# A change to a kernel

A Trainium2 kernel in Tile. Each change is traced through the code before it is run; then its result is given, and at the end why.

## The inputs

From the reference program:

~~~python
D_MODEL = 1024
BATCH = 1
SEQ = 256
DEPTH = 2
CHUNK = 64
EPS = 1e-6
ROPE_BASE = 10000.0
RET_HEADS = 4
RET_DIM = 128
RET_VDIM = 128
ATT_HEADS = 8
ATT_DIM = 64
ATT_LEFT_CHUNKS = 8
REL_CLIP = 128
REL_SIZE = CHUNK - 1 + REL_CLIP + 1
SB_HEADS = 16
SB_DIM = 64
SB_BLOCK = 128
N_EXPERTS = 16
N_GROUPS = 4
TOP_K = 2
D_EXPERT = 512
N_EVEN = (DEPTH + 1) // 2
N_ODD = DEPTH // 2
RET_W = RET_HEADS * RET_DIM
RET_VW = RET_HEADS * RET_VDIM
ATT_W = ATT_HEADS * ATT_DIM
EVEN_IN = 2 * RET_W + 2 * RET_VW + 3 * ATT_W
EVEN_MIX = RET_VW + ATT_W
EVEN_SPLITS = (RET_W, 2 * RET_W, 2 * RET_W + RET_VW, 2 * RET_W + 2 * RET_VW,
               2 * RET_W + 2 * RET_VW + ATT_W, 2 * RET_W + 2 * RET_VW + 2 * ATT_W)
SB_W = SB_HEADS * SB_DIM
ODD_IN = 3 * SB_W
HEAD_DIM = 64
ROPE_DIM = HEAD_DIM // 4
ROPE_THETA = 500000.0
Q_BLOCK = 128
FOX_HEADS = D_MODEL // (2 * HEAD_DIM)
NSA_HEADS = D_MODEL // (2 * HEAD_DIM)
NSA_KV_GROUPS = 2
NSA_HPG = NSA_HEADS // NSA_KV_GROUPS
def setup_inputs(seed=0):
    out = dict(first_inputs(seed))
    for name, value in second_inputs(seed + 1).items():
        if name != "x":
            out[name + "_2"] = value
    return out
def setup_inputs(seed=0):
    import zlib
    import numpy as np
    out = dict(_drawn_inputs(seed))
    spreads = {}
    factors = {'att_q_norm_g': 8.0,
     'att_k_norm_g': 3.837,
     'ev_cmp_pos_k_2': 29.431,
     'ev_cmp_pos_v_2': 4.089,
     'od_lambda_2': 8.0,
     'od_subln_g_2': 64.0,
     'att_rel_bias': 3.241}
    for name, (base, spread) in spreads.items():
        noise = np.random.default_rng([zlib.crc32(name.encode()), seed]).standard_normal(out[name].shape)
        drawn = base * np.exp(spread * noise) if base else spread * noise
        out[name] = __import__('jax').numpy.asarray(drawn.astype(out[name].dtype))
    for name, factor in factors.items():
        out[name] = (out[name] * factor).astype(out[name].dtype)
    return out
~~~

## The kernel

This version passes the check below. Parts that the changes do not touch are left out, as marked.

~~~python
import math
from collections import deque
from contextlib import ExitStack, contextmanager
import numpy as np
import concourse.bass as bass
import concourse.tile as tile
from concourse import mybir
from concourse._compat import with_exitstack
F32 = mybir.dt.float32
F32R = mybir.dt.float32r
BF16 = mybir.dt.bfloat16
I32 = mybir.dt.int32
# ... lines 13 to 16 left out
DRAM = bass.MemoryType.DRAM
P = 128
D = 1024
S = 256
# ... lines 21 to 29 left out
FIRST = 2
# ... lines 31 to 34 left out
NE = 16
# ... lines 36 to 46 left out
def _pack(parts):
# ... lines 48 to 55 left out
    return np.ascontiguousarray(np.concatenate(cols, axis=1)), offs
def shape_constants():
    i = np.arange(P)
    r, q = i[:, None], i[None, :]
    qpos = i[:, None] + 128 * np.arange(2)[None, :]
    cmpm = np.where(16 * np.arange(16)[None, None, :] + 31 <= qpos[:, :, None], 0.0, NEG)
    cmpm[:, :, 15] = NEG
    inv2 = (500000.0 ** (-np.arange(0, 16, 2, dtype=np.float64) / 16)).astype(np.float32)
    keep, ko = _pack([
        ("ident", np.eye(P)),
        ("inv2", np.tile(inv2[None, :], (P, 1))),
        ("ones", np.ones((P, P))),
        ("before", np.tile(np.concatenate([np.arange(4)[None, :] > np.arange(4)[:, None],
                                           np.arange(4)[None, :] < np.arange(4)[:, None]], axis=1).reshape(1, 32), (P, 1))),
# ... lines 70 to 76 stand in the diff
    ])
    masks, _ = _pack([
        ("causal", np.where(q <= r, 0.0, NEG)),
        ("stick", np.where(r < q, 0.0, NEG)),
        ("chunk", np.where(q // 64 <= r // 64, 0.0, NEG)),
        ("lexc", r < q),
    ])
    sums, _ = _pack([
        ("nlinc", -1.0 * (r <= q)),
        ("nones", -np.ones((P, P))),
        ("nuinc", -1.0 * (r >= q)),
    ])
    t = np.arange(S)
    ret = np.zeros((P, 4, 256))
# ... lines 91 to 99 left out
    idx = np.clip(255 - u, -63, 128) + 63
    hot = (np.arange(192)[:, None] == idx[None, :]).astype(np.float32)
# ... lines 102 to 108 left out
class Net:
    def __init__(self, ctx, tc, I, C, ko, fo):
        self.tc, self.nc, self.I, self.C = tc, tc.nc, I, C
# ... lines 112 to 114 left out
        self.gp = en(tc.tile_pool(name="gp", bufs=1))
        self.ring = en(tc.tile_pool(name="ring", bufs=RING))
        self.hl = en(tc.tile_pool(name="hl", bufs=HL))
        self.sp = en(tc.tile_pool(name="sp", bufs=2))
        self.htp = en(tc.tile_pool(name="ht", bufs=1))
        self.turn, self.nload = [self.ring] * RING, 0
        self.ps = en(tc.tile_pool(name="ps", bufs=8, space=PSUM))
        self.dram = en(tc.tile_pool(name="dram", bufs=1, space=DRAM))
# ... lines 123 to 127 left out
    def shared(self, name):
        with self.tc.tile_pool(name=name, bufs=SHARED, reuse_waits="tile") as self.xr:
# ... lines 130 to 151 left out
    def bank(self, shape, name="bk", dt=F32):
        t = self.ps.tile([P, 512], dt, tag="bk", name=name)
        n = int(np.prod(shape[1:]))
        v = t[:, :n]
        if len(shape) == 3:
            v = v.rearrange("p (a b) -> p a b", a=shape[1])
        elif len(shape) == 4:
            v = v.rearrange("p (a b c) -> p a b c", a=shape[1], b=shape[2])
        return v[: shape[0]]
# ... lines 161 to 164 left out
        ps = self.bank([P, 4, P], name="warm")
# ... lines 166 to 169 left out
    def copy(self, out, in_):
        self.flip ^= 1
        if self.flip:
            self.nc.scalar.copy(out, in_)
        else:
            self.nc.vector.tensor_copy(out, in_)
    def split(self, src, hi, lo):
        self.nc.scalar.copy(hi, src)
        self.nc.vector.tensor_tensor(lo, src, hi.bitcast(F32), op=ALU.subtract)
    def load(self, src):
        if len(src.shape) == 4:
            raw = self.slot([P, src.shape[2], src.shape[3]])
            for g in range(2):
                self.nc.sync.dma_start(raw[64 * g:64 * g + 64], src[g])
            return raw
        return self.fetch(self.slot([P, src.shape[0] // P, src.shape[1]]), src)
    def slot(self, shape):
# ... lines 187 to 194 stand in the diff
        a, b = src.shape[1:]
        w = self.hl.tile([P, 2, a, b], F32R, tag="w", name="hl")
        pin(self.nc.scalar.copy(w[:, 0], src))
        pin(self.nc.vector.tensor_tensor(w[:, 1], src, w[:, 0].bitcast(F32), op=ALU.subtract))
# ... lines 199 to 203 left out
    def plan_rows(self, W, ks=None):
# ... lines 205 to 214 left out
    def plan_out(self, W, order=None, halves=()):
# ... lines 216 to 225 left out
    def plan_ffn(self, l):
        def raw(w, f):
# ... lines 228 to 230 left out
            sl = (slice(None), slice(b, b + 1)) if w == "ffn_wd_2" else \
# ... lines 232 to 244 left out
        I = self.I
# ... lines 246 to 288 left out
    def split_ahead(self, n):
        if self.hold:
            n = 1 if n > AHEAD else self.pre
        while len(self.split_units) < n and self.stream and self.stream[0] is not None \
                and (self.live < HL or not self.split_units):
            W, key, src, sl = self.stream.popleft()
# ... lines 295 to 298 left out
    def prefetch(self, n):
        for e in list(self.stream)[:n]:
            if e is None:
                return
            W, key, src, sl = e
# ... lines 304 to 323 left out
    def mm3(self, out, lt, rt, start, stop, pinned=False):
        (lh, ll), (rh, rl) = lt, rt
        mm = self.nc.tensor.matmul
        pin = self.tc.keep_in_program_order if pinned else lambda i: i
        pin(mm(out, lh, rh, start=start, stop=False))
        pin(mm(out, lh, rl, start=False, stop=False))
        pin(mm(out, ll, rh, start=False, stop=stop))
# ... lines 331 to 345 left out
    def step(self, w):
# ... lines 347 to 381 left out
    def lin_rows(self, hT, W, evac):
# ... lines 383 to 386 left out
        for t in range(2):
            ps = self.bank([P, n], name="lin")
            for k0 in range(0, nk, ku):
# ... lines 390 to 392 left out
                for k in range(k0, k0 + ku):
                    sl = (slice(None), k, slice(128 * t, 128 * t + 128))
# ... lines 395 to 421 left out
    def mean_square(self, src, t, out=None):
# ... lines 423 to 436 left out
        ps = self.bank([P, 4, P], name="tr")
# ... lines 438 to 440 left out
    def norm_cols(self, ps, hT, t, k0, A=None, B=None, both=False):
        nc = self.nc
        V, Sc = nc.vector, nc.scalar
        sl = (slice(None), slice(k0, k0 + 4), slice(128 * t, 128 * t + 128))
# ... lines 445 to 450 left out
            f = self.sp.tile([P, 4, P], F32, tag="e1", name="hTf")
# ... lines 452 to 463 left out
        f = self.sp.tile([P, 4, P], F32, tag="e1", name="hTf")
# ... lines 465 to 473 left out
        V.tensor_tensor(lo, f, hi.bitcast(F32), op=ALU.subtract)
    def norm_tile(self, src, ts, xn, tx, hT, t, A=None, B=None):
# ... lines 476 to 479 left out
    def norm_T(self, src, A, B=None, hT=None):
        xn = self.sp.tile([P, 2, D], F32, tag="xn", name="xn", bufs=1)
        hT = hT or self.hT_tiles()
# ... lines 483 to 495 left out
    def norm_raw(self, ap, A, hT=None, after=None, warm=0):
        rs = ap.tile([P, 2], F32, name="rs")
        hT = hT or self.hT_tiles()
# ... lines 499 to 513 left out
        ps = self.bank([P, S], name="rsb")
# ... lines 515 to 518 left out
        self.nc.scalar.activation(R, ps, AF.Copy, scale=scale)
# ... lines 520 to 526 left out
    def rows_T(self, rows, oT, k0, n, t, scale=None):
# ... lines 528 to 530 left out
        ps = self.bank([P, n, P], name="trr")
        for k in range(n):
            self.tr(ps[:, k, :], rows[:, 128 * k:128 * k + 128])
        sl = (slice(None), slice(k0, k0 + n), slice(128 * t, 128 * t + 128))
# ... lines 535 to 543 left out
        nc, I = self.nc, self.I
# ... lines 545 to 551 left out
        self.tok = self.gp.tile([P, 2], BF16, name="tok")
# ... lines 553 to 562 left out
        cc = self.sp.tile([8, P], F32, tag="gt", name="cc")
# ... lines 564 to 570 left out
        I = self.I
        v = self.sp.tile([P, P], F32, tag="e2", name="v1")
# ... lines 573 to 577 left out
        ps = self.bank([P, P], name="vt")
# ... lines 579 to 581 left out
        nc, I = self.nc, self.I
# ... lines 583 to 588 left out
        nc.vector.tensor_copy(self.tok, self.k("tok"))
# ... lines 590 to 609 left out
        mk = self.sp.tile([P, 4 * P], F32, tag="e2", name="mk")
# ... lines 611 to 618 left out
        self.modc, self.moda, self.gate = [], [], {}
# ... lines 620 to 633 left out
        nc, I = self.nc, self.I
        for l, w, half in [self.ada_todo.popleft() for _ in range(n)]:
            if w in (2, 5) and half == 0:
                self.gate[l, w] = self.sp.tile([P, D], F32, tag="gate", name="gate")
# ... lines 638 to 640 left out
                row = self.sp.tile([P, 512], F32, tag="gt", name="adarow")
# ... lines 642 to 656 left out
                row = self.sp.tile([P, 512], F32, tag="gt", name="adarow")
# ... lines 658 to 687 left out
    def out_start(self, oT, W, ks, parts, order=None):
# ... lines 689 to 735 left out
                tmp = self.sp.tile([P, 512], F32, tag="gt" if t else "e2", name="gt2")
# ... lines 737 to 741 left out
    def post_norm(self, ps, t, gbc, rs=None, out=None):
# ... lines 743 to 750 left out
            tmp.append(self.sp.tile([P, 512], F32, tag="e2", name="gt2"))
# ... lines 752 to 764 left out
        g = self.sp.tile([P, D], F32, tag="gate", name="gain")
# ... lines 766 to 770 left out
    def add_mask(self, ps, mask, stop=True):
# ... lines 772 to 774 left out
        pin = self.tc.keep_in_program_order
        ps = [self.bank([P, 384], name="sc") for _ in qk]
# ... lines 777 to 780 left out
    def att_rows(self, ap, ps, more=None, mask=None, scale=1.0, tag=""):
# ... lines 782 to 792 left out
        for t, sl in ((0, slice(0, 128)), (1, slice(128, 384))):
# ... lines 794 to 796 left out
    def p_T(self, ap, p, bufs=2):
        ps = self.bank([P, 384], name="pT")
# ... lines 799 to 805 left out
        mm = self.nc.tensor.matmul
# ... lines 807 to 809 left out
    def weights_rows(self, ap, ps, more=None, mask=None, gate=None):
        V = self.nc.vector
# ... lines 812 to 815 left out
        for t, cs in ((0, slice(0, 128)), (1, slice(128, 384))):
# ... lines 817 to 826 left out
    def rel_setup(self, ap):
        nc, I = self.nc, self.I
        hot = self.sp.tile([96, 2, 384], F32, tag="xn", name="hot", bufs=1)
# ... lines 830 to 833 left out
        pt = self.bank([96, 2, 8], name="rbT")
        for a in range(2):
            self.tr(pt[:, a, :], rb[:, 96 * a:96 * a + 96])
        rbT = self.sp.tile([96, 2, 8], F32, tag="gt", name="rbT")
# ... lines 838 to 841 left out
        ext = self.sp.tile([8, 384], F32, tag="gt", name="rbE")
# ... lines 843 to 845 left out
    def mixer0(self):
        nc, I = self.nc, self.I
        W = I["even_w_in"][0]
        fo = self.fo
        with self.phase("m0") as ap:
            oT = ap.tile([P, KD, S], F32R, name="oTh"), ap.tile([P, KD, S], F32R, name="oTl")
            ft = self.room()[:, 0:self.C["first"].shape[1]]
# ... lines 853 to 859 left out
            xn = self.sp.tile([P, 2, D], F32, tag="xn", name="xn", bufs=1)
# ... lines 861 to 891 left out
                    t1 = self.sp.tile([P, 4, 2, 64], F32, tag="e1", name="e1")
                    t2 = self.sp.tile([P, 4, 2, 64], F32, tag="e2", name="e2")
# ... lines 894 to 909 left out
                    sq = self.sp.tile([P, 512], F32, tag="e1", name="e1")
                    nc.scalar.activation(sq, ps, AF.Square)
                    ss = self.sp.tile([P, 8], F32, tag="ss8", name="ss8")
# ... lines 913 to 916 left out
                    qn = self.sp.tile([P, 8, 64], F32, tag="e2", name="e2")
# ... lines 918 to 930 left out
            def begun():
                ps = {}
                def half(c, k0, units, done):
                    for t in range(2):
                        if (c, t) not in ps:
                            ps[c, t] = self.bank([P, 512], name="lin")
                        for j in range(2):
                            wh, wl = units[j]
                            for k in range(2):
                                kk = k0 + 2 * j + k
                                sl = (slice(None), kk, slice(128 * t, 128 * t + 128))
# ... lines 942 to 978 left out
            def ret_out(h):
                sl = slice(128 * h, 128 * h + 128)
# ... lines 981 to 984 left out
                sq = self.sp.tile([P, 512], F32, tag="e1", name="e1")
# ... lines 986 to 989 left out
                g = self.sp.tile([P, 4, 128], F32, tag="e2", name="e2")
# ... lines 991 to 1034 left out
        V = nc.vector
# ... lines 1036 to 1040 left out
        ps = self.bank([P, 4, 4], name="abp")
# ... lines 1042 to 1047 left out
        rwa = self.sp.tile([P, KD, NE], F32, tag="gt", name="rwa")
        self.rwp = self.sp.tile([P, KD, 2, NE], F32R, tag="e1", name="rwp")
        V.tensor_tensor(rwa, self.rw, A.unsqueeze(2).to_broadcast([P, KD, NE]), op=ALU.mult)
        hi, lo = self.rwp[:, :, 0, :], self.rwp[:, :, 1, :]
        self.tc.keep_in_program_order(nc.scalar.copy(hi, rwa))
        V.tensor_tensor(lo, rwa, hi.bitcast(F32), op=ALU.subtract)
        rwb = self.sp.tile([P, KD, NE], F32, tag="gt", name="rwb")
        V.tensor_tensor(rwb, self.rw, B.unsqueeze(2).to_broadcast([P, KD, NE]), op=ALU.mult)
# ... lines 1056 to 1059 left out
    def moe(self, l):
        nc, I, tc = self.nc, self.I, self.tc
        V = nc.vector
        mm = nc.tensor.matmul
        A, B = self.scale_shift(l, 1)
        with self.phase(f"moe{l}", MOE_RING, True) as mp:
# ... lines 1066 to 1068 left out
            pin = tc.keep_in_program_order
            rbias = self.rbias
            gate = self.gate[l, 5]
            slots = self.k("slots")
            kept = self.sp.tile([P, 4, 256], F32R, tag="gate", name="kept")
            xn = self.sp.tile([P, 2, D], F32, tag="xn", name="xn", bufs=1)
# ... lines 1075 to 1082 stand in the diff
                for k in range(KD):
                    for i in range(2):
                        mm(ps, rwp[:, k, :, :].rearrange("p a e -> p (a e)"), hT[i][:, k, 128 * t:128 * t + 128],
                           start=k + i == 0, stop=k + i == KD)
                lg[t] = self.sp.tile([2 * NE, P], F32, tag="gt", name="lg")
                nc.scalar.copy(lg[t], ps)
            def scored(t):
                pl = self.bank([P, NE], name="rlT")
                mm(pl, lg[t], self.fold, start=True, stop=True)
                V.scalar_tensor_tensor(sc[:, t, :], pl, rs[t], rb, op0=ALU.mult, op1=ALU.add)
            def parts(t):
                for c in range(2):
                    sl = (slice(None), t, slice(512 * c, 512 * c + 512))
                    hi, lo = (e[sl].rearrange("p (k q) -> p k q", k=4) for e in (xh, xl))
# ... lines 1097 to 1107 stand in the diff
                self.warm(WARM[t])
            for t in range(2):
                scored(t)
# ... lines 1111 to 1117 stand in the diff
                c = self.sp.tile([P, n, 4, 8], F32, tag="gt", name=nm + "c")
                own = val.unsqueeze(3).to_broadcast([P, n, 4, 4])
                other = val.unsqueeze(2).to_broadcast([P, n, 4, 4])
                V.tensor_tensor(c[:, :, :, 0:4], other, own, op=ALU.is_gt)
                V.tensor_tensor(c[:, :, :, 4:8], other, own, op=ALU.is_ge)
                m = self.k("before").rearrange("p (a b) -> p a b", a=4).unsqueeze(1).to_broadcast([P, n, 4, 8])
                V.tensor_tensor(c, c, m, op=ALU.mult)
                r = mp.tile([P, n, 4], F32, name=nm + "r")
                V.tensor_reduce(r, c, axis=AX.X, op=ALU.add)
                return r
            sel4 = sel.rearrange("p t (g e) -> p (t g) e", e=4)
            pair = mp.tile([P, 8, 6], F32, name="pair")
# ... lines 1130 to 1146 left out
            rk = mp.tile([P, 2, 16], F32, name="rk")
# ... lines 1148 to 1152 left out
            cnt = mp.tile([1, 8], F32, name="cnt")
            V.tensor_reduce(cnt, pc.rearrange("p (a b) -> p a b", b=2), axis=AX.X, op=ALU.max)
            V.tensor_scalar(cnt[:, 0:FIRST], cnt[:, 0:FIRST], 32.0, None, op0=ALU.add)
            V.tensor_reduce(cnt[:, 0:1], cnt, axis=AX.X, op=ALU.max)
            cnti = mp.tile([1, 8], I32, name="cnti")
            V.tensor_copy(cnti, cnt)
            cs = mp.tile([P, 2, 16], F32, name="cs")
            V.tensor_tensor(cs, sc, pick, op=ALU.mult)
            den = mp.tile([P, 2], F32, name="den")
            V.tensor_reduce(den, cs, axis=AX.X, op=ALU.add)
            V.reciprocal(den, den)
            V.tensor_tensor(cs, cs, den.unsqueeze(2).to_broadcast([P, 2, 16]), op=ALU.mult)
# ... lines 1165 to 1183 stand in the diff
                for b0 in range(k0, k1, 2):
                    ph = self.bank([P, 2, 256], name="ph")
                    for b in range(2):
                        for i, (t, xx) in enumerate(((0, xh), (0, xl), (1, xh), (1, xl))):
                            pin(mm(ph[:, b, :], xx[:, t, 128 * (b0 + b):128 * (b0 + b) + 128], oneh[t],
                                   start=i == 0, stop=i == 3))
                    for b in range(2):
                        k = b0 + b
# ... lines 1192 to 1204 stand in the diff
                                            op=ALU.is_equal)
                        ones_of.append(o)
            def indices():
# ... lines 1208 to 1231 stand in the diff
                        o = out[:, 4:8, :]
                        V.tensor_tensor(o, pt, self.ab[:, 0, b, :].unsqueeze(2).to_broadcast([P, 4, n]), op=ALU.mult)
                        V.tensor_tensor(o, o, self.ab[:, 1, b, :].unsqueeze(2).to_broadcast([P, 4, n]), op=ALU.add)
                        continue
# ... lines 1236 to 1263 stand in the diff
                pg = self.bank([P, 512], name="pg")
                pu = self.bank([P, 512], name="pu")
                for w, pp in ((W[0], pg), (W[1], pu)):
                    for k in range(KD):
                        if p == 0 and w is W[0] and k == 4:
                            gather(4, 8)
                        for j in range(2):
                            pin(mm(pp[64 * j:64 * j + 64, :], hg[0][:, p % 2, k, 64 * j:64 * j + 64], w[j][k // 4][:, k % 4, :],
                                   start=k == 0, stop=k == KD - 1, tile_position=(0, 64 * j)))
                if between:
                    between()
                if p == 0:
                    indices()
# ... lines 1277 to 1300 stand in the diff
                V.tensor_copy(out, pt)
            def scatter(py, t, c, Sm, eh, el):
                mm(py, Sm, eh, start=True, stop=False)
                mm(py, Sm, el, start=False, stop=True)
                xs = self.x[:, t, 512 * c:512 * c + 512]
                V.tensor_tensor(xs, xs, py, op=ALU.add)
            def down(W, hidT, Sm, ws, last=False):
                eo = self.htp.tile([P, 4, 512], F32R, tag="hThi", name="eo")
                po = [self.bank([P, 512], name="po") for c in range(2)]
                for k0 in (0, 2):
                    for c in range(2):
                        for k in range(k0, k0 + 2):
                            for j in range(2):
                                pin(mm(po[c][64 * j:64 * j + 64, :], hidT[:, k, 64 * j:64 * j + 64],
# ... lines 1315 to 1321 left out
                for c in range(2):
                    cs = slice(512 * c, 512 * c + 512)
                    of = self.sp.tile([P, 512], F32, tag="gt", name="of")
                    V.scalar_tensor_tensor(of, po[c], ws, gate[:, cs], op0=ALU.mult, op1=ALU.mult)
                    if last and c:
                        back(1)
                    nc.scalar.copy(eh[c], of)
                    lo = V.tensor_tensor(el[c], of, eh[c].bitcast(F32), op=ALU.subtract)
                    if last:
                        pin(lo)
                    if last and c == 0:
                        self.table("natural_log_exp_and_others")
                self.pending = back
                if last:
                    back(3)
# ... lines 1337 to 1355 stand in the diff
                src = hd.rearrange("p (b q k) -> p b k q", b=2, k=2)
                for k in range(4):
                    self.tr(pt[:, k, :], src[:, k // 2, k % 2, :])
                nc.scalar.activation(hidT, pt[:, :, 0:64], AF.Silu)
                V.tensor_tensor(hidT, hidT, pt[:, :, 64:128], op=ALU.mult)
                return Sm, ws
            def more_down(W, hidT, Sm, ws):
                po = self.bank([P, 512], name="po")
                for k in range(4):
                    for i in range(4):
                        j, c = i % 2, i // 2
                        mm(po[32 * i:32 * i + 32, :], hidT[:, k, 32 * j:32 * j + 32],
                           W[2][j][k // 2][:, k % 2, 512 * c:512 * c + 512], start=k == 0, stop=k == 3,
                           tile_position=(0, 32 * i))
                of = self.sp.tile([P, 512], F32, tag="gt", name="of")
                for c in range(2):
                    h = slice(64 * c, 64 * c + 64)
                    V.scalar_tensor_tensor(of[h, :], po[h, :], ws[h, :], gate[h, 512 * c:512 * c + 512], op0=ALU.mult,
                                           op1=ALU.mult)
                eh, el = (self.sp.tile([P, 512], F32R, tag="e1", name="eoa") for i in range(2))
                self.split(of, eh, el)
                for c in range(2):
                    h = slice(64 * c, 64 * c + 64)
# ... lines 1379 to 1443 stand in the diff
                if p < FIRST:
                    down(W, *up(p, W))
                    continue
                count = nc.values_load(cnti[0:1, p:p + 1], min_val=0, max_val=S, engines=engines)
# ... lines 1448 to 1454 stand in the diff
    def mixer1(self):
        nc, I = self.nc, self.I
        W = I["odd_w_in"][0]
        V, Sc = nc.vector, nc.scalar
        mm = nc.tensor.matmul
        with self.phase("m1", 1) as ap:
            oT = ap.tile([P, KD, S], F32R, name="oTh"), ap.tile([P, KD, S], F32R, name="oTl")
# ... lines 1462 to 1473 left out
            us = self.sp.tile([P, 5, 384], F32R, tag="xn", name="us", bufs=1)
# ... lines 1475 to 1491 left out
                    u = self.sp.tile([P, 384], F32, tag="e1", name="u")
# ... lines 1493 to 1518 left out
            pin = self.tc.keep_in_program_order
            first = self.sp.tile([P, 2, P], F32, tag="e2", name="sums")
# ... lines 1521 to 1535 left out
    def rope_setup(self):
        nc = self.nc
        V = nc.vector
        with self.tc.tile_pool(name="rp", bufs=1) as rp:
# ... lines 1540 to 1570 left out
        V, G = self.nc.vector, self.nc.gpsimd
        cos, sin = (a[:, t, :].unsqueeze(1).to_broadcast([P, nh, 8]) for a in self.trig)
        x1, x2 = view[:, :, 0:8], view[:, :, 8:16]
        a = self.sp.tile([P, 4, nh, 8], F32, tag="e2", name="rope")
# ... lines 1575 to 1580 left out
    def mixer2(self):
        nc, I = self.nc, self.I
        V, Sc, G = nc.vector, nc.scalar, nc.gpsimd
        mm = nc.tensor.matmul
        W = I["ev_w_in_2"][0]
        with self.phase("m2") as ap:
# ... lines 1587 to 1607 left out
            def rows(c0, n, more=None):
                def evac(t, ps):
                    self.scaled(R[:, t, c0 - 1536:c0 - 1536 + n], ps, rs[:, t:t + 1])
                    if more is not None:
                        more(t)
                return self.lin_rows(hT, W[:, c0:c0 + n], evac)
# ... lines 1614 to 1637 left out
                qs = self.sp.tile([P, 4, 2, 64], F32, tag="gt", name="qs")
# ... lines 1639 to 1653 left out
            def forget():
# ... lines 1655 to 1664 left out
                pg = self.bank([72, S], name="fall")
# ... lines 1666 to 1671 left out
            def compressed():
# ... lines 1673 to 1683 left out
                for i, (nm, c0) in enumerate((("k", 520), ("v", 648))):
                    px = self.bank([P, 2, 2, 64], name="cx")
# ... lines 1686 to 2013 left out
            def rows(t, hT):
                units.extend(self.unit(W) for W in (wg, wg, wu, wu) if t == 0)
                pairs.append(self.bank([P, 2, 256], name="pr"))
                for j in range(2):
                    for i in range(2):
                        wh, wl = units[2 * i + j]
                        for k in range(4):
                            sl = (slice(None), 4 * j + k, slice(128 * t, 128 * t + 128))
                            self.mm3(pairs[t][:, i, :], (hT[0][sl], hT[1][sl]), (wh[:, k, :], wl[:, k, :]),
                                     i + j + k == 0, i + j == 2 and k == 3)
                        if t:
                            self.free()
# ... lines 2026 to 2046 left out
            def up(f):
                pp = [self.bank([P, 2, 256], name="pgu") for _ in range(2)]
                for i, W in enumerate((wg, wu)):
                    wh, wl = self.unit(W)
                    for k in range(KD):
                        mm(pp[i], wh[:, k, :], both[:, :, k, :], start=k == 0, stop=False)
                        mm(pp[i][:, 0, :], wl[:, k, :], hi[:, k, :], start=False, stop=k == KD - 1)
                    self.free()
                g, u = (ap.tile([P, 256], F32, tag=n, name=n, bufs=3) for n in "gu")
                if not rsb:
                    rsb.append(self.spread(ap, rs))
                for i, e in enumerate((g, u)):
                    Sc.copy(e, pp[i][:, 1, :])
                    V.tensor_tensor(e, pp[i][:, 0, :], e, op=ALU.add)
                    if i == 0:
                        V.tensor_tensor(g, g, rsb[0], op=ALU.mult)
                        Sc.activation(g, g, AF.Silu)
                V.tensor_tensor(g, g, u, op=ALU.mult)
                gh = ap.tile([P, 256], F32R, tag="gh", name="gh", bufs=6)
                gl = ap.tile([P, 256], F32R, tag="gl", name="gl", bufs=6)
                self.split(g, gh, gl)
                act[f] = gh, gl
# ... lines 2069 to 2151 left out
def kernel(**inputs):
# ... lines 2153 to 2161 left out
    C = {}
    for name, a in consts.items():
        arrays[f"const_{name}"] = a
        C[name] = nc.dram_tensor(f"const_{name}", a.shape, F32, kind="ExternalInput").ap()
# ... lines 2166 to 2170 left out
~~~

## The check

Each version is built for the chip and then run in the instruction-level simulator with its race detector on. The run must end, and the outputs must be finite and agree with the reference within bounds. A version can fail by a data race, a semaphore race, a deadlock, NaN or inf, wrong values, a read of memory that it has not written, or a refusal by the build. The simulator fills memory that was never written with NaN and refuses most reads of bytes that still belong to an earlier tile. Tile gives a tile its slot at its first write; tiles of one tag take their slots in the order in which the code first writes them, while other ready work may be reordered; a deadlock over slots is found when the kernel is built. The race detector takes semaphore waits and drains, with what follows from them, as order. Queue order serves between TensorE's matmuls and transposes, except in the row-tile case below; on another engine it does not order a compute instruction's write after an earlier compute instruction's read, whatever the distance. It also counts as data races, when nothing orders them, two engines on one PSUM bank and 32-partition quadrant, reads included; two matmuls from different row tiles of one tiling mode into one bank and quadrant; and two Pool instructions in which different Q7 cores both read or both write the same 16 partitions, the cores being counted from each operand's start partition. A wait on an engine's compute instruction covers its earlier compute instructions. Most reads of SBUF or PSUM bytes last written under another tensor's name are refused, padding included.

## Change 1, to the kernel above

~~~diff
--- before.py
+++ after.py
@@ -70,7 +70,7 @@
         ("selfox", np.arange(72)[:, None] % 64 == np.arange(8)[None, :]),
         ("head16", i[:, None] // 16 == np.arange(8)[None, :]),
         ("sum32", i[:, None] % 32 == np.arange(32)[None, :]),
-        ("tok", i[:, None] + 128 * np.arange(2)[None, :]),
+        ("tok", 1 + i[:, None] + 128 * np.arange(2)[None, :]),
         ("slots", np.tile(np.arange(1, 257), (P, 1))),
         ("cmpm", cmpm.reshape(P, 32)),
         ("even", np.concatenate([r == 2 * np.arange(64)[None, :], r == 2 * np.arange(64)[None, :] + 1], axis=1)),
@@ -187,8 +187,8 @@
         pool = self.turn[self.nload % len(self.turn)]
         self.nload += 1
         return pool.tile(shape, F32, tag="hTlo" if pool is self.htp else "w", name="w")
-    def fetch(self, raw, src, rows="(k p) n -> p k n"):
-        self.nc.sync.dma_start(raw, src.rearrange(rows, p=P))
+    def fetch(self, raw, src, rows="(k p) n -> p k n", by=None):
+        (by or self.nc.sync).dma_start(raw, src.rearrange(rows, p=P))
         return raw
     def wsplit(self, src):
         pin = self.tc.keep_in_program_order
@@ -1075,8 +1075,7 @@
             hT = self.hT_tiles()
             rwp, rb = self.rwp, self.rb
             sc = mp.tile([P, 2, 16], F32, name="sc")
-            xh = mp.tile([P, 2, D], F32R, name="xh")
-            xl = mp.tile([P, 2, D], F32R, name="xl")
+            xh, xl = (mp.tile([P, 2, D + NE], F32R, tag=n, name=n)[:, :, 0:D] for n in ("xh", "xl"))
             lg, rs = {}, {}
             def logits(t):
                 ps = self.bank([2 * NE, P], name="rl")
@@ -1097,11 +1096,12 @@
                     src = xn[sl].rearrange("p (q k) -> p k q", k=4)
                     pin(nc.scalar.copy(hi, src))
                     pin(nc.gpsimd.tensor_tensor(lo, src, hi.bitcast(F32), op=ALU.subtract))
+            xd = self.dram.tile([S, D + NE], F32, name="xd")
             for t in range(2):
                 for k0 in (0, 4):
                     self.norm_cols(self.norm_turn(self.x, t, k0), hT, t, k0)
                 rs[t] = self.norm_rows(self.x, t, xn, t)
-            xd = self.dram.tile([S, D], F32, name="xd")
+                pin(nc.gpsimd.dma_start(xd[128 * t:128 * t + 128, 0:D], xn[:, t, :]))
             parts(0)
             for t in range(2):
                 logits(t)
@@ -1111,7 +1111,6 @@
             self.warm(WARM[2])
             nc.scalar.activation(sc, sc, AF.Sigmoid)
             parts(1)
-            nc.gpsimd.dma_start(xd.rearrange("(t p) d -> p t d", p=P), xn)
             sel = mp.tile([P, 2, 16], F32, name="sel")
             V.tensor_tensor(sel, sc, rbias.unsqueeze(1).to_broadcast([P, 2, 16]), op=ALU.add)
             def rank(val, n, nm):
@@ -1165,19 +1164,17 @@
             ch = mp.tile([P, 2, 16], F32R, name="ch")
             cl = mp.tile([P, 2, 16], F32R, name="cl")
             self.split(cs, ch, cl)
+            nc.gpsimd.dma_start(xd[:, D:].rearrange("(t p) e -> p t e", p=P), cs)
             def hot(ps, c0, n):
                 m, ohs = 2 * len(ps), []
                 io = slots[:, c0:c0 + n].unsqueeze(1).to_broadcast([P, m, n])
                 for t in range(2):
-                    if m == 4:
-                        oh = kept[:, t, :].rearrange("p (e s) -> p e s", e=m)
-                    else:
-                        oh = mp.tile([P, m, n], F32R, tag=f"oh{m}{t}", name="oh")
+                    oh = kept[:, t, :].rearrange("p (e s) -> p e s", e=m)
                     e = rk[:, t, 2 * ps[0]:2 * ps[0] + m].unsqueeze(2).to_broadcast([P, m, n])
                     V.tensor_tensor(oh, e, io, op=ALU.is_equal)
                     ohs.append(oh.rearrange("p e s -> p (e s)"))
                 return ohs
-            hg = []
+            hg, own_places = [], []
             def gather(k0, k1):
                 if not hg:
                     hg.append(self.sp.tile([P, 2, KD, P], F32, tag="xn", name="hg", bufs=1))
@@ -1192,13 +1189,14 @@
                         nc.scalar.activation(hg[0][:, :, k, :], ph[:, b, :].rearrange("p (a c) -> p a c", a=2), AF.Identity,
                                              scale=self.ab[:, 0, k // 4, k % 4:k % 4 + 1],
                                              bias=self.ab[:, 1, k // 4, k % 4:k % 4 + 1])
-            ones_of, idx, got = [], mp.tile([P, 16], I32, name="idx"), []
+            oneh, ones_of, idx, got = [], [], mp.tile([P, 16], I32, name="idx"), []
+            number = mp.tile([P, 16], F32, name="number")
             def tokens_of():
                 for h in range(2):
                     for t in range(2):
-                        o = self.sp.tile([P, 3, 192], BF16, tag=("e2", "gt")[h], name="ohb")
+                        o = self.sp.tile([P, 3, 256], BF16, tag=("e2", "gt")[h], name="ohb")
                         e = rk[:, t, 4 + 6 * h:10 + 6 * h].rearrange("p (q j) -> p q j", j=2).unsqueeze(3)
-                        for c, n, s0 in ((0, 64, 0), (128, 32, 64)):
+                        for c, n, s0 in ((0, 64, 0), (128, 32, 64), (192, 32, 64)):
                             V.tensor_tensor(o[:, :, c:c + 2 * n].rearrange("p q (j s) -> p q j s", j=2),
                                             e.to_broadcast([P, 3, 2, n]),
                                             slots[:, s0:s0 + n].unsqueeze(1).unsqueeze(1).to_broadcast([P, 3, 2, n]),
@@ -1208,24 +1206,28 @@
                 px = self.bank([P, 16], name="px")
                 for p in range(2, 8):
                     h, q = (p - 2) // 3, (p - 2) % 3
-                    for c, n, col in ((0, 128, p), (128, 64, 8 + p)):
+                    for c, col in ((0, p), (128, 8 + p)):
                         for t in range(2):
-                            mm(px[0:n, col:col + 1], ones_of[2 * h + t][:, q, c:c + n], self.tok[:, t:t + 1],
+                            mm(px[:, col:col + 1], ones_of[2 * h + t][:, q, c:c + 128], self.tok[:, t:t + 1],
                                start=t == 0, stop=t == 1)
-                V.tensor_copy(idx[:, 2:8], px[:, 2:8])
-                V.tensor_copy(idx[0:64, 10:16], px[0:64, 10:16])
-                got.extend(mp.tile([P, 2, D], F32, tag=n, name=n) for n in ("xh", "xl"))
+                none = self.sp.tile([P, 16], F32, tag="ss8", name="none")
+                V.tensor_copy(number[:, 2:], px[:, 2:])
+                V.tensor_scalar(none[:, 2:], number[:, 2:], 0.5, 2.0 * S, op0=ALU.is_lt, op1=ALU.mult)
+                V.scalar_tensor_tensor(idx[:, 2:], number[:, 2:], -1.0, none[:, 2:], op0=ALU.add, op1=ALU.add)
+                for n in ("xh", "xl"):
+                    got.append(mp.tile([P, 2, D + NE], F32, tag=n, name=n))
+                    V.memset(got[-1][:, :, D:], 0.0)
                 rows(0, 2)
                 rows(0, 3)
                 rows(1, 2)
             def rows(i, p):
-                n = 64 if i else 128
-                nc.gpsimd.indirect_dma_start(got[i][0:n, p % 2, :], None, xd[:, :],
-                                             bass.IndirectOffsetOnAxis(ap=idx[0:n, 8 * i + p:8 * i + p + 1], axis=0))
-            def columns(src, n, out):
+                nc.gpsimd.indirect_dma_start(got[i][:, p % 2, :], None, xd[:, :],
+                                             bass.IndirectOffsetOnAxis(ap=idx[:, 8 * i + p:8 * i + p + 1], axis=0),
+                                             bounds_check=S - 1, oob_is_err=False)
+            def columns(src, n, out, banks=None):
                 src = src.rearrange("r (b q k) -> r b k q", b=2, k=4)
                 for b in range(2):
-                    pt = self.bank([P, 4, n], name="hgT")
+                    pt = banks[b].rearrange("p (k n) -> p k n", k=4) if banks else self.bank([P, 4, n], name="hgT")
                     for k in range(4):
                         self.tr(pt[:, k, :], src[:, b, k, :])
                     if b:
@@ -1236,28 +1238,31 @@
                     for k in range(4):
                         nc.scalar.activation(out[:, k, :], pt[:, k, :], AF.Identity, scale=self.ab[:, 0, b, k:k + 1],
                                              bias=self.ab[:, 1, b, k:k + 1])
-            def places(oh, p, r):
+            def places(oh, p):
                 pS = self.bank([P, 256], name="pS")
                 pw = self.bank([P, 16], name="pw")
                 for t in range(2):
                     self.tr(pS[:, 128 * t:128 * t + 128], oh[t].bitcast(F32))
                     mm(pw, oh[t], ch[:, t, :], start=t == 0, stop=False)
                     mm(pw, oh[t], cl[:, t, :], start=False, stop=t == 1)
-                Sm = kept[:, 3 if r else 2, :]
-                if not r:
-                    ws = mp.tile([P, 1], F32, tag="ws", name="ws", bufs=3)
-                else:
-                    ws = mp.tile([P, 1], F32, tag="wsa", name="wsa")
+                Sm = kept[:, 2, :]
+                ws = mp.tile([P, 1], F32, tag="ws", name="ws", bufs=3)
                 nc.scalar.copy(Sm, pS)
-                m = 32 if r else 64
-                for i in range(P // m):
-                    e = 2 * p + i % 2
-                    nc.scalar.copy(ws[m * i:m * i + m, :], pw[m * i:m * i + m, e:e + 1])
+                for j in range(2):
+                    h = slice(64 * j, 64 * j + 64)
+                    nc.scalar.copy(ws[h, :], pw[h, 2 * p + j:2 * p + j + 1])
+                return Sm, ws
+            def known(p, i, Sm):
+                V.tensor_scalar(Sm, slots, number[:, 8 * i + p:8 * i + p + 1], None, op0=ALU.is_equal)
+                ws = mp.tile([P, 1], F32, tag=("ws", "wsa")[i], name="ws", bufs=(3, 1)[i])
+                m = 32 if i else 64
+                for g in range(P // m):
+                    h, e = slice(m * g, m * g + m), D + 2 * p + g % 2
+                    nc.scalar.copy(ws[h, :], got[i][h, p % 2, e:e + 1])
                 return Sm, ws
             def up(p, W, between=None):
-                nonlocal oneh
                 if p == 0:
-                    oneh = hot((0, 1), 0, 64)
+                    oneh.extend(hot((0, 1), 0, 64))
                     gather(0, 4)
                     tokens_of()
                 q = slice(128 * (p % 2), 128 * (p % 2) + 128)
@@ -1277,24 +1282,23 @@
                 if self.pending:
                     self.pending(2)
                 hd = self.sp.tile([P, 512], F32, tag="e1", name="hd")
-                nc.scalar.activation(hd, pg, AF.Silu)
-                V.tensor_tensor(hd, hd, pu, op=ALU.mult)
+                pin(nc.scalar.activation(hd, pg, AF.Silu))
+                pin(V.tensor_tensor(hd, hd, pu, op=ALU.mult))
                 hidT = self.sp.tile([P, 4, P], F32, tag="e2", name="hidT")
                 turn_hidden(hd, hidT)
                 if self.pending:
                     self.pending(2)
-                Sm, ws = places([oneh[t][:, q] for t in range(2)], p, 0)
+                Sm, ws = places([oneh[t][:, q] for t in range(2)], p) if p < FIRST else own_places.pop(0)
                 if 1 <= p < 7:
-                    columns(got[0][:, (p + 1) % 2, :], P, hg[0][:, (p + 1) % 2])
+                    columns(got[0][:, (p + 1) % 2, 0:D], P, hg[0][:, (p + 1) % 2])
+                    own_places.append(known(p + 1, 0, kept[:, p % 2, :]))
                     if p < 6:
                         rows(1, p + 2)
                     if p < 5:
                         rows(0, p + 3)
-                if p in (1, 3, 5):
-                    oneh = hot((p + 1, p + 2), 0, 64)
                 return hidT, Sm, ws
-            def turn_hidden(hd, out):
-                pt = self.bank([P, 4, P], name="hT")
+            def turn_hidden(hd, out, bank=None):
+                pt = bank.rearrange("p (k n) -> p k n", k=4) if bank is not None else self.bank([P, 4, P], name="hT")
                 src = hd.rearrange("p (b q k) -> p b k q", b=2, k=2)
                 for k in range(4):
                     self.tr(pt[:, k, :], src[:, k // 2, k % 2, :])
@@ -1337,19 +1341,15 @@
                     if l:
                         self.split_ahead(PRE)
             def more_up(p, W, hidT):
-                oh = hot((p,), 64, 32)
                 hga = self.sp.tile([P, KD, 64], F32, tag="e1", name="hga")
-                columns(got[1][0:64, p % 2, :], 64, hga)
+                columns(got[1][0:64, p % 2, 0:D], 64, hga)
                 pp = self.bank([P, 512], name="pgu")
                 for k in range(KD):
                     for i in range(4):
                         c, j = i // 2, i % 2
                         mm(pp[32 * i:32 * i + 32, :], hga[:, k, 32 * j:32 * j + 32], W[c][j][k // 4][:, k % 4, :],
                            start=k == 0, stop=k == KD - 1, tile_position=(0, 32 * i))
-                twice = self.sp.tile([P, 2, 2, 64], F32R, tag="gt", name="ohd")
-                for t in range(2):
-                    V.tensor_copy(twice[:, t], oh[t].unsqueeze(1).to_broadcast([P, 2, 64]))
-                Sm, ws = places([twice[:, t].rearrange("p c s -> p (c s)") for t in range(2)], p, 1)
+                Sm, ws = known(p, 1, kept[:, 3, :])
                 hd = self.sp.tile([P, 512], F32, tag="gt", name="hda")
                 nc.scalar.copy(hd, pp)
                 pt = self.bank([P, 4, P], name="hT")
@@ -1379,65 +1379,60 @@
                     for t in range(2):
                         scatter(self.bank([P, 512], name="py"), t, c, Sm[h, 128 * t:128 * t + 128], eh[h, :], el[h, :])
             engines = (mybir.EngineType.PE, mybir.EngineType.DVE, mybir.EngineType.Activation)
-            def weights(src, step, p, into=None):
+            def weights(src, step, p):
                 w = I[src][l, 2 * p], I[src][l, 2 * p + 1]
                 n = w[0].shape[1]
-                into = [t.rearrange("p (k n) -> p k n", n=n) for t in into or [self.slot([P, 2048]) for i in range(4)]]
+                into = [self.slot([P, 2048]).rearrange("p (k n) -> p k n", n=n) for i in range(4)]
                 cut = [(j, k0) for k0 in range(0, w[0].shape[0], step) for j in range(2)]
                 t = [self.fetch(raw, w[j][k0:k0 + step, :], "(p k) n -> p k n") for raw, (j, k0) in zip(into, cut)]
                 return t[0::2], t[1::2]
             def first_two(p):
                 return [weights("exp_w_gate", 512, p), weights("exp_w_up", 512, p)]
-            def rest():
-                W.extend(first_two(6))
-                self.spare = [self.slot([P, 2048]) for i in range(4)]
-                left = nc.values_load(cnti[0:1, 0:1], min_val=0, max_val=2 * S, engines=engines + (mybir.EngineType.SP,))
+            def rest(p, t):
+                left = nc.values_load(cnti[0:1, 0:1], min_val=0, max_val=2 * S,
+                                      engines=engines + (mybir.EngineType.Pool,))
                 with tc.If(left > 96):
+                    wv = mp.tile([P, 16], F32, tag="wv", name="wv")
+                    space = [e.rearrange("p a d -> p (a d)")[:, 0:2048] for e in got]
+                    hc = hg[0][:, (p + 1) % 2]
+                    hid = self.sp.tile([P, 4, P], F32, tag="e1", name="hide")
+                    banks = [self.bank([P, 512], name="be") for i in range(6)]
+                    V.tensor_scalar(wv[:, 0:2 * FIRST], rk[:, t, 0:2 * FIRST], 64.0, None, op0=ALU.is_gt)
+                    V.tensor_scalar(wv[:, 2 * FIRST:], rk[:, t, 2 * FIRST:], 96.0, None, op0=ALU.is_gt)
+                    V.tensor_tensor(wv, wv, cs[:, t, :], op=ALU.mult)
+                    nc.gpsimd.dma_start(space[0][:, 0:D], xd[128 * t:128 * t + 128, 0:D])
+                    columns(space[0][:, 0:D], P, hc, banks[0:2])
                     n = 0
-                    wv = mp.tile([P, 16], F32, name="wv")
-                    ft = self.spare[0][:, 0:1024]
-                    hc = self.spare[0][:, 1024:2048].rearrange("p (k n) -> p k n", n=P)
-                    hid = self.spare[0][:, 0:512].rearrange("p (k n) -> p k n", n=P)
-                    for t in range(2):
-                        V.tensor_scalar(wv[:, 0:2 * FIRST], rk[:, t, 0:2 * FIRST], 64.0, None, op0=ALU.is_gt)
-                        V.tensor_scalar(wv[:, 2 * FIRST:], rk[:, t, 2 * FIRST:], 96.0, None, op0=ALU.is_gt)
-                        V.tensor_tensor(wv, wv, cs[:, t, :], op=ALU.mult)
-                        nc.sync.dma_start(ft, xd[128 * t:128 * t + 128, :])
-                        columns(ft, P, hc)
-                        for e in range(NE):
-                            ps = []
-                            for src in ("exp_w_gate", "exp_w_up"):
-                                ps.append(self.bank([P, 512], name="pe"))
-                                for b in range(2):
-                                    w = self.spare[1 + n % 3].rearrange("p (k n) -> p k n", n=512)
-                                    n += 1
-                                    self.fetch(w, I[src][l, e][512 * b:512 * b + 512, :], "(p k) n -> p k n")
-                                    for k in range(4):
-                                        mm(ps[-1], hc[:, 4 * b + k, :], w[:, k, :], start=b + k == 0, stop=b + k == 4)
-                            hd = self.sp.tile([P, 512], F32, tag="gt", name="hde")
-                            nc.scalar.activation(hd, ps[0], AF.Silu)
-                            V.tensor_tensor(hd, hd, ps[1], op=ALU.mult)
-                            turn_hidden(hd, hid)
-                            po = [self.bank([P, 512], name="poe") for c in range(2)]
+                    def fetched(src, nd):
+                        nonlocal n
+                        n += 1
+                        return self.fetch(space[n % 2].rearrange("p (k n) -> p k n", n=nd), src, "(p k) n -> p k n", nc.gpsimd)
+                    for e in range(NE):
+                        for i, src in enumerate(("exp_w_gate", "exp_w_up")):
                             for b in range(2):
-                                w = self.spare[1 + n % 3].rearrange("p (k n) -> p k n", n=D)
-                                n += 1
-                                self.fetch(w, I["exp_w_down"][l, e][256 * b:256 * b + 256, :], "(p k) n -> p k n")
-                                for k in range(2):
-                                    for c in range(2):
-                                        mm(po[c], hid[:, 2 * b + k, :], w[:, k, 512 * c:512 * c + 512], start=b + k == 0,
-                                           stop=b + k == 2)
-                            for c in range(2):
-                                sl = slice(512 * c, 512 * c + 512)
-                                of = self.sp.tile([P, 512], F32, tag="gt", name="ofe")
-                                V.scalar_tensor_tensor(of, po[c], wv[:, e:e + 1], gate[:, sl], op0=ALU.mult, op1=ALU.mult)
-                                V.tensor_tensor(self.x[:, t, sl], self.x[:, t, sl], of, op=ALU.add)
-            oneh, W = None, []
+                                w = fetched(I[src][l, e][512 * b:512 * b + 512, :], 512)
+                                for k in range(4):
+                                    mm(banks[2 + i], hc[:, 4 * b + k, :], w[:, k, :], start=b + k == 0, stop=b + k == 4)
+                        hd = self.sp.tile([P, 512], F32, tag="gt", name="hde")
+                        nc.scalar.activation(hd, banks[2], AF.Silu)
+                        V.tensor_tensor(hd, hd, banks[3], op=ALU.mult)
+                        turn_hidden(hd, hid, banks[0])
+                        for b in range(2):
+                            w = fetched(I["exp_w_down"][l, e][256 * b:256 * b + 256, :], D)
+                            for k in range(2):
+                                for c in range(2):
+                                    mm(banks[4 + c], hid[:, 2 * b + k, :], w[:, k, 512 * c:512 * c + 512], start=b + k == 0,
+                                       stop=b + k == 2)
+                        for c in range(2):
+                            sl = slice(512 * c, 512 * c + 512)
+                            of = self.sp.tile([P, 512], F32, tag="gt", name="ofe")
+                            V.scalar_tensor_tensor(of, banks[4 + c], wv[:, e:e + 1], gate[:, sl], op0=ALU.mult, op1=ALU.mult)
+                            V.tensor_tensor(self.x[:, t, sl], self.x[:, t, sl], of, op=ALU.add)
+                    for i, q in ((0, p + 1), (1, p + 1), (0, p + 2)):
+                        if q < 8:
+                            rows(i, q)
             for p in range(8):
-                if p != 6:
-                    W = first_two(p)
-                    self.spare = None
-                W = W[-2:] + [weights("exp_w_down", 256, p, self.spare)]
+                W = first_two(p) + [weights("exp_w_down", 256, p)]
                 if p == 7:
                     self.turn, self.nload = [self.ring] * RING, 0
                     self.resume()
@@ -1448,7 +1443,7 @@
                 hidT = self.sp.tile([P, 4, 64], F32, tag="e2", name="hidTb")
                 with tc.If(count > 64):
                     Sm, ws = more_up(p, W, hidT)
-                own = up(p, W, rest if p == 5 else None)
+                own = up(p, W, (lambda: rest(p, p - 5)) if p in (5, 6) else None)
                 with tc.If(count > 64):
                     more_down(W, hidT, Sm, ws)
                 down(W, *own, p == 7)
~~~

### Trace

1. Hunks in order.
- `tok` becomes 1..256 (BF16 tile).
- `fetch` takes an issuing engine.
- `xh`, `xl`: tags "xh", "xl", width D+NE = 1040, viewed 0:D.
- `xd` [256, 1040]; `xn` goes to columns 0:D per tile from GpSimd; the old DMA goes.
- `cs` goes to `xd[:, D:]`.
- `hot` writes only `kept`; new `own_places`, `oneh`, `number`.
- `ohb` [P,3,256], tags e2/gt, third block.
- `indices`: `px` on 128 rows, `none` (tag ss8), `idx`, `got` with memset of D:.
- `rows`: 128 rows, bounds check.
- `columns`, `turn_hidden` take banks.
- `places` loses `r`; `known` builds Sm in `kept`, ws from `got`.
- `up`: two pins, `known(p+1, 0, kept[:, p % 2])`.
- `more_up` uses `known(p, 1, kept[:, 3])`.
- `rest(p, t)` at p = 5, 6: `got` as weight space, `hg` half, six banks, e1 `hide`, reloads.

2. Token numbers. 1..256 are exact in bf16, and the one-hot has at most one 1 per column, so `px` holds token+1 or 0. For 0: `none` = 512, `idx` = -1+512 = 511 > S-1, so the row is out of bounds. For 256: `idx` = 255. `px` columns 2..7 and 10..15 are written on all 128 rows.

3. `V.tensor_copy(number[:, 2:], px[:, 2:])` reads columns 2..15 of `px`. The matmul loop writes `col` = p and 8+p for p in 2..7, that is 2..7 and 10..15. Columns 8 and 9 are written by no matmul. The old code copied `px[:, 2:8]` and `px[0:64, 10:16]`, exactly the written part. Each `start=True` clears bits only; the Trainium skill, page "PSUM — Partial Sum Buffer", states that bytes a matmul does not write keep their old data. `px` is a new tile of tag "bk" from the eight-slot pool, whose banks have been used by earlier tiles ("warm", "tr", "ph", "lin") on all partitions at bytes 32..39. Those bytes therefore belong to an earlier tile name, and the check refuses most reads of bytes last written under another name, padding included. `indices()` is called unconditionally at `if p == 0`, in the first `moe`. No line between `self.bank([P, 16], name="px")` and the copy writes columns 8, 9. The refused read follows on every schedule.

4. Does the build fail earlier on space? Growth in `mp`: tags xh and xl from 8192 to 8320 bytes each, `number` 64 bytes, `wv` unchanged; the tags `oh20`, `oh21` (256 bytes each) go. `ohb` is 1536 bytes, under the 2048 bytes of e2 and gt. `none` adds at most 32 bytes per ss8 slot before padding. The growth is small; the total cannot be formed.

5. Does the build deadlock over PSUM in `rest`? `pg`, `pu` are live across `between()`, since their readers come after it. Six "be" banks make 8 of 8. `self.pending` allocates its banks outside the block: `back` is left out. The `po` banks of the previous `down` are read in `down` itself, into `of`, so they are released without the block. Inside the block `columns` and `turn_hidden` use `banks`, no ninth bank. Bank 0 is reused by `turn_hidden` after `columns` read it; Tile orders the write after the read. The count holds exactly.

6. SBUF slots in `rest`. `hide` is e1 with two slots. At p = 5 `hga` (e1) was consumed inside the earlier `If`; `hd` of p = 4 is read by `turn_hidden` before. `eh`, `el` of `down` come from lines left out, beside `eo` of tag hThi. `hde`, `ofe`, `ofe` rotate through two gt slots: `hde` is released after the transposes, so the first `ofe` and the second each find a slot. The weight ring is no longer touched in the block, and `W` for p = 6 now loads in the main loop as for other p. No cycle shows in the printed lines.

7. Operand legality. `fetched` copies F32 to F32 tiles from GpSimd, a plain SWDGE copy. `space` is `p (a d)` 0:2048 of 2080 contiguous elements. `V.tensor_scalar(Sm, slots, number[...])` has a [P,1] fp32 scalar and SBUF operands from partition 0. `nc.scalar.copy(ws[h, :], got[i][h, ...])` starts at 0, 32, 64, 96 on both sides. `V.memset(got[-1][:, :, D:], 0.0)` is SBUF. The `cs` DMA has 64-byte runs, partition on dim 0 of the SBUF side. `idx` as I32 output of a VectorE instruction converts exact values below 2^24.

8. Skipped rows in `got`. `got` is a new tile in the slot of `xh`/`xl`; only columns D: are memset. `rows(0, 2)` leaves a row with `idx` 511 untouched if the bounds check skips it. The Trainium skill does not say what an out-of-bounds row of an indirect DMA receives. With 256 tokens × 2 picks over 16 experts, about 32 of 64 slots are empty. `columns(got[0][:, 0, 0:D], ...)` at p = 1 then reads rows last written as `xh`. The new tiles carry the names "xh", "xl", the same as the old, so whether that counts as another name is not settled by the printed lines. It comes after step 3 in any case: `rows` needs `idx`, which needs `number`.

9. `xd` before the gathers. Columns 0:D are written per t after `norm_rows`, columns D: after `cs` is normalised; Tile tracks the DRAM tile, so `rows` waits for the three DMAs. `hg` reuses tag xn (one slot) after both DMAs and `parts` have read `xn`.

10. `kept` rotation. `oneh` sits in halves 0, 1 and is read by `gather` and by `places` at p = 0, 1. At p = 1, after `places`, `known(2, 0, kept[:, 1])` overwrites half 1; p = 2 writes half 0, p = 3 half 1. The scatter for p = 2 (half 1) is pending and runs through `self.pending(2)` twice in `up(3)`, before `known(4, 0, kept[:, 1])` at its end. `ws` with three slots has at most two or three live. `slots` 1..256 against token+1 gives Sm[slot, token]; empty slots give a zero row. The third `ohb` block repeats slots 65..96 on rows 64..127, matching `more_down` with `g % 2` as expert. The values trace correctly.

11. Reloads after `rest`. At p = 5, `got[0]` held pair 6 (half 0) and pair 7 (half 1), `got[1]` half 0 pair 6; the list reloads (0,6), (1,6), (0,7). At p = 6 it reloads (0,7), (1,7). `hc` is half (p+1)%2, rewritten by `columns` later in `up`. Stale weights in D: of empty rows are finite and meet zero rows of Sm. This closes.

12. Weighing. The read of `px` columns 8 and 9 in step 3 is certain once the first `moe` reaches `indices()`, and it precedes the possible stale read of skipped `got` rows in step 8. The build risks (eight of eight banks, e1 slots, space) would come first but do not follow from the printed lines. The forecast is a refused read of memory that still holds another tile's data.

Verdict before the run: it reads memory that it has not written, or goes out of bounds (chance of passing: 10 in 100).

### Result

The version read memory that it had not written, or went out of bounds.

~~~text
RuntimeError: Attempt to read data for psum tensor px_2025 (id: 118) accessed memory that's potentially conflicting with
  - warm_1795 (line 153, id: 103)
  - pc_1877 (line 153, id: 110)
~~~

## Trying a fix

Step 3 found it: `px_2025` columns 8 and 9, read by the widened `number` copy, still belong to `warm_1795` and `pc_1877`. All arithmetic must skip these columns, or `number` hands them on. A whole memset covers the skipped rows of `got`.

~~~diff
--- before.py
+++ after.py
@@ -1212,10 +1212,11 @@
                                start=t == 0, stop=t == 1)
                 none = self.sp.tile([P, 16], F32, tag="ss8", name="none")
-                V.tensor_copy(number[:, 2:], px[:, 2:])
-                V.tensor_scalar(none[:, 2:], number[:, 2:], 0.5, 2.0 * S, op0=ALU.is_lt, op1=ALU.mult)
-                V.scalar_tensor_tensor(idx[:, 2:], number[:, 2:], -1.0, none[:, 2:], op0=ALU.add, op1=ALU.add)
+                pv, nv, ov, iv = (a.rearrange("p (i c) -> p i c", i=2)[:, :, 2:8] for a in (px, number, none, idx))
+                V.tensor_copy(nv, pv)
+                V.tensor_scalar(ov, nv, 0.5, 2.0 * S, op0=ALU.is_lt, op1=ALU.mult)
+                V.scalar_tensor_tensor(iv, nv, -1.0, ov, op0=ALU.add, op1=ALU.add)
                 for n in ("xh", "xl"):
                     got.append(mp.tile([P, 2, D + NE], F32, tag=n, name=n))
-                    V.memset(got[-1][:, :, D:], 0.0)
+                    V.memset(got[-1][:, :, :], 0.0)
                 rows(0, 2)
                 rows(0, 3)
~~~

The views cover columns 2 to 7 and 10 to 15, exactly those the matmuls write and `rows` and `known` use. The full memset gives skipped gather rows finite bytes under the new names and adds no space. What may still show is what the first fault hid: the eight of eight banks in `rest`, races around the reused `got`, or rounding. The build has already been passed, so passing is more likely than not. Chance of passing: 72 in 100.

The patched version passed the check.

The run confirms that reading columns 2 to 7 and 10 to 15 through the views clears the refusal; the patched version was not run on a chip. It cures the fault and gives up no part of the change. The cause's "All arithmetic must skip these columns" is too strong: giving them a value first would also serve. The views were not run without the wider memset of `got`, so its need is not proven.

## Why change 1 failed

The deciding rule is the check's: most reads of bytes last written under another tile's name are refused, whether or not the values are used later. Before the change, the two narrow copies into `idx` kept to the columns and partitions that the matmuls had written.

By the code, only the checker objects: stale columns 8 and 9 flow into `number`, `none` and `idx`, but `8 * i + p` selects only 2..7 and 10..15 (not run on a chip).

The trace in hindsight. Step 3 decided it, though its list of earlier tiles was partly a guess. Steps 5, 6 and 10 rested on left-out lines (`back`, `eh`, `el`), and step 4 formed no total. The failing run had already reached the simulator, so space and slot deadlock were settled for that version, and the patch adds no tile; the eight banks that the try still feared could no longer deadlock over slots. Step 8 stays open: the patched version clears all of `got` before the first gathers, so its run does not show whether the check would accept the skipped rows without that. What the chip leaves in such rows is not run.

To carry over. When separate copies out of a PSUM tile are merged into one wide slice, list the columns and partitions that have been written under that tile and compare them with the slice. A gap that no write has covered, as columns 8 and 9 here, is a read of an earlier tile's bytes or of bytes never written.
